# A change to a kernel

A Trainium2 kernel in Tile for eight cores. Each change is traced through the code before it is run; then its result is given, and at the end why.

## The inputs

From the reference program:

~~~python
D_MODEL = 1024
BATCH = 1
SEQ = 2048
DEPTH = 1
HEAD_DIM = 64
A_HEADS = 6
A_WIDTH = A_HEADS * HEAD_DIM
GMLP_CHUNK = 128
POOL_WINDOWS = (2, 4, 8, 16)
B_GROUPS = len(POOL_WINDOWS)
B_GROUP_DIM = 64
B_WIDTH = B_GROUPS * B_GROUP_DIM
DILATED_CONFIGS = ((128, 1), (512, 4), (2048, 16))
C_HEADS_PER_GROUP = 2
C_GROUPS = len(DILATED_CONFIGS)
C_HEADS = C_GROUPS * C_HEADS_PER_GROUP
C_WIDTH = C_HEADS * HEAD_DIM
C_OUT_WIDTH = C_HEADS_PER_GROUP * HEAD_DIM
MIX_WIDTH = A_WIDTH + B_WIDTH + C_WIDTH
IN_WIDTH = 2 * A_WIDTH + B_WIDTH + 3 * C_WIDTH
OUT_WIDTH = A_WIDTH + B_WIDTH + C_OUT_WIDTH
N_BUCKETS = 32
MAX_DISTANCE = 1024
MEM_LEN = 256
X_HEADS = 4
X_HEAD_DIM = D_MODEL // X_HEADS
D_FF = 128 * ((8 * D_MODEL // 3 + 127) // 128)
CONV_WIDTH = 3
EPS = 1e-6
NEG_INF = -1e30
kernel_name = "hybrid_gmlp_pool_dilated_encoder"
~~~

The reference program's inputs, by name, type and shape, before any split over the cores:

~~~text
x: bfloat16 [1, 2048, 1024]
mem: bfloat16 [1, 256, 1024]
rel_table: bfloat16 [32, 6]
mem_norm_g: bfloat16 [1024]
norm_mix_g: bfloat16 [1, 1024]
w_in: bfloat16 [1, 1024, 2176]
b_in: bfloat16 [1, 2176]
gmlp_v_g: bfloat16 [1, 6, 64]
gmlp_w_s: bfloat16 [1, 6, 128, 128]
gmlp_b_s: bfloat16 [1, 6, 128]
pool_w: bfloat16 [1, 4, 64, 64]
pool_b: bfloat16 [1, 4, 64]
pool_scale: bfloat16 [1, 256]
w_out: bfloat16 [1, 768, 1024]
b_out: bfloat16 [1, 1024]
norm_mem_g: bfloat16 [1, 1024]
xattn_w_q: bfloat16 [1, 1024, 1024]
xattn_w_kv: bfloat16 [1, 1024, 2048]
xattn_w_o: bfloat16 [1, 1024, 1024]
xattn_b_o: bfloat16 [1, 1024]
norm_ffn_g: bfloat16 [1, 1024]
ffn_w_up: bfloat16 [1, 1024, 5632]
ffn_b_up: bfloat16 [1, 5632]
ffn_conv_w: bfloat16 [1, 3, 5632]
ffn_conv_b: bfloat16 [1, 5632]
ffn_w_down: bfloat16 [1, 2816, 1024]
ffn_b_down: bfloat16 [1, 1024]
final_norm_g: bfloat16 [1024]
~~~

## The kernel

This version passes the check below.

~~~python
import contextlib
import functools
import math
import numpy as np
import ml_dtypes
from concourse import mybir
import concourse.bass as bass
from concourse.libnrt import TRN2_NUM_CORES_PER_NODE, PhysicalAddress, get_dma_mask_from_physical, logical_to_physical_core_id
BF = mybir.dt.bfloat16
F32 = mybir.dt.float32
HF = mybir.dt.float16
ACT = mybir.ActivationFunctionType
ALU = mybir.AluOpType
AX = mybir.AxisListType
GROUPS = [list(range(8))]
EPS = 1e-6
NEG = -1e30
FT = 22
SYNC = mybir.DependencyInfo(mybir.DependencyClass.Sync, mybir.DependencyReason.DATA)
def input_shard_spec():
    return {"x": (None, ("core_a", "core_b", "hbm"), None)}
def _bucket(rel):
    nb = 16
    ret = (rel > 0).astype(np.int32) * nb
    n = np.abs(rel)
    large = 8 + (np.log(np.maximum(n, 1) / 8) / math.log(1024 / 8) * 8).astype(np.int32)
    large = np.minimum(large, nb - 1)
    return ret + np.where(n < 8, n, large)
TW = (640, 320, 144)
T0 = (0, 640, 960)
def _onehot(g, c=0):
    first = (-320, -128, -15 - 16 * c)[g]
    delta = np.arange(TW[g]) + first
    ok = np.abs(delta) <= 64
    b = _bucket(delta * (1, 4, 16)[g])
    idx = np.arange(TW[g])
    out = np.zeros((33, TW[g]), np.float32)
    out[b[ok], idx[ok]] = 1.0
    out[32, idx[~ok]] = NEG
    return out
@functools.cache
def _route(node, phys):
    at = [logical_to_physical_core_id(lg, node, trn_type="TRN2") for lg in range(TRN2_NUM_CORES_PER_NODE)]
    lg = at.index(phys)
    first = lg - lg % 8
    root = at[first]
    masks = [get_dma_mask_from_physical(p, root) for p in at[first:first + 8]]
    return lg % 8, root, masks[lg % 8], sum(bin(m).count("1") for m in masks)
def _percore():
    out = np.zeros((8, 128, 40), np.float32)
    wins = (2, 4, 8, 16)
    pos = np.arange(2048)
    for c in range(8):
        for t in range(2):
            for half in range(2):
                w = wins[2 * t + half]
                cnt = np.clip(pos + w // 2, 0, 2048) - np.clip(pos - w // 2, 0, 2048)
                corr = 1.0 / cnt
                rows = slice(64 * half, 64 * half + 64)
                out[c, rows, 8 * t:8 * t + 8] = corr[256 * c:256 * c + 8]
                out[c, rows, 16 + 8 * t:24 + 8 * t] = corr[256 * c + 248:256 * c + 256]
        out[c, :, 32] = NEG if c == 0 else 0.0
        out[c, :, 33] = NEG if c == 7 else 0.0
        out[c, :, 34] = 0.0 if c == 0 else 1.0
        out[c, :, 35] = 0.0 if c == 7 else 1.0
        out[c, :, 36] = -1.0 if c == 0 else 0.0
        out[c, :, 37] = -1.0 if c == 7 else 0.0
        for half in range(2):
            out[c, 64 * half:64 * half + 64, 38] = 1.0 / wins[half]
            out[c, 64 * half:64 * half + 64, 39] = 1.0 / wins[2 + half]
    return out
def kernel(tc, ins, outs):
    nc = tc.nc
    V, S, P, T = nc.vector, nc.scalar, nc.gpsimd, nc.tensor
    pid = nc.partition_id()
    ident_d = nc.inline_tensor(np.eye(128).astype(ml_dtypes.bfloat16), name="ident_c")
    oh_s = np.concatenate([_onehot(0), _onehot(1)], 1).astype(ml_dtypes.bfloat16)
    oh_c = np.stack([_onehot(2, c) for c in range(8)]).astype(ml_dtypes.bfloat16)
    onehot_d = nc.inline_tensor(oh_s, name="onehot_c")
    onehot2_d = nc.inline_tensor(oh_c, name="onehot2_c")
    percore_d = nc.inline_tensor(_percore(), name="percore_c")
    def after(inst, *deps):
        for d in deps:
            tc.add_manual_dep(inst.ins, d.ins.name, SYNC, reason="order")
        return inst
    es = contextlib.ExitStack()
    with es:
        one = es.enter_context(tc.tile_pool(name="one", bufs=1))
        ring = es.enter_context(tc.tile_pool(name="ring", bufs=8))
        ntmp = es.enter_context(tc.tile_pool(name="ntmp", bufs=2))
        dram = es.enter_context(tc.tile_pool(name="dram", bufs=1, space=bass.MemoryType.DRAM))
        ps = es.enter_context(tc.psum_pool(name="ps", bufs=4))
        ps2s = contextlib.ExitStack()
        ps2 = ps2s.enter_context(tc.psum_pool(name="ps2", bufs=2))
        def bank(dt=F32):
            return ps.tile([128, 512 if dt == F32 else 1024], dt, name="bank", tag="bank")
        def bank2():
            return ps2.tile([128, 2, 512], F32, name="bank2", tag="bank2")
        mixes = contextlib.ExitStack()
        mix = mixes.enter_context(tc.tile_pool(name="mix", bufs=1))
        tmp = mixes.enter_context(tc.tile_pool(name="tmp", bufs=2))
        ENG = mybir.EngineType
        order = contextlib.ExitStack()
        order.enter_context(tc.manual_schedule(engines={ENG.PE, ENG.Activation, ENG.DVE, ENG.Pool, ENG.SP}))
        def vrow(name):
            return ins[name][:].flatten().rearrange("(r c) -> r c", c=128)
        warm = mix.tile([128, 512], BF, name="warm")
        V.memset(warm[:], 1.0)
        tabx = mix.tile([33, 6], BF, name="tabx")
        V.memset(tabx[:], 1.0)
        ident = one.tile([128, 128], BF, name="ident")
        S.dma_start(out=ident[:], in_=ident_d[:, :])
        x = ins["x"][0]
        xb = mix.tile([128, 2, 1024], BF, name="xb")
        for t in range(2):
            nc.sync.dma_start(out=xb[:, t, :], in_=x[128 * t:128 * t + 128, :])
        rowsA = mix.tile([25, 128], BF, name="rowsA")
        S.dma_start(out=rowsA[0:8, :], in_=vrow("norm_mix_g"))
        S.dma_start(out=rowsA[8:25, :], in_=vrow("b_in"))
        w_in = ins["w_in"][0].rearrange("(k p) c -> p k c", p=128)
        def load_win(c0, n, dep=()):
            w = ring.tile([128, 8, 512], BF, name="wr", tag="wr")
            after(nc.sync.dma_start(out=w[:, :, 0:n], in_=w_in[:, :, c0:c0 + n]), *dep)
            return w
        w_k = load_win(1408, 384)
        w_v = load_win(1792, 384)
        w_q = load_win(1024, 384)
        w_z = load_win(768, 256)
        oh = mix.tile([33, 1104], BF, name="oh")
        S.dma_start(out=oh[:, 0:960], in_=onehot_d[:, :])
        P.dma_start(out=tabx[0:32, :], in_=ins["rel_table"][:, :])
        P.dma_start(out=oh[:, 960:1104], in_=onehot2_d[bass.ds(pid, 1), :, :].rearrange("o p c -> (o p) c"))
        pc = one.tile([128, 40], F32, name="pc")
        P.dma_start(out=pc[:], in_=percore_d[bass.ds(pid, 1), :, :].rearrange("o p c -> (o p) c"))
        offs = {}
        rowsC = mix.tile([31, 128], BF, name="rowsC")
        r = 0
        cdma = []
        for nm, n in (("gmlp_v_g", 3), ("pool_b", 2), ("pool_scale", 2), ("mem_norm_g", 8), ("norm_mem_g", 8), ("norm_ffn_g", 8)):
            offs[nm] = (r, r + n)
            cdma.append((rowsC[r:r + n, :], vrow(nm)))
            r += n
        for o, i in cdma[:4]:
            P.dma_start(out=o, in_=i)
        kvb0 = mix.tile([128, 10, 2, 2, 64], HF, name="kvb0")
        kvb1 = mix.tile([128, 2, 11, 256], HF, name="kvb1")
        kvb2 = mix.tile([128, 2, 8, 256], HF, name="kvb2")
        zxa = mix.tile([128, 10, 2, 2, 8], HF, name="zxa")
        hxa = one.tile([128, 10, 16], HF, name="hxa")
        mall = one.tile([128, 8, 512], HF, name="mall")
        mhalf = one.tile([128, 12], F32, name="mhalf")
        V.memset(mhalf[:], -0.5)
        V.memset(kvb0[:, 0:10:9], 0.0)
        V.memset(zxa[:, 0:10:9], 0.0)
        V.memset(hxa[:, 0:10:9, :], 0.0)
        V.memset(kvb1[:, :, 0, :], 0.0)
        V.memset(kvb1[:, :, 9:11, :], 0.0)
        idh = one.tile([128, 128], HF, name="idh")
        V.tensor_copy(out=idh[:], in_=ident[:])
        cces = contextlib.ExitStack()
        cc = cces.enter_context(tc.collective(replica_groups=GROUPS, shared_outs=[kvb0[:], kvb1[:], kvb2[:], zxa[:], mall[:], hxa[:]], sems=6))
        qblk = [mix.tile([128, 4, 2, 64], HF, name=f"qblk{g}") for g in range(2)]
        qblk.append(mix.tile([128, 4, 4, 2, 16, 4], HF, name="qblk2"))
        for qb in qblk:
            V.memset(qb[:], 0.0)
        def norm_sq(ss, xt, half, n=512):
            junk = ntmp.tile([128, 1024], BF, name="junk", tag="junk", bufs=1)
            S.activation(junk[:, 0:n], xt, ACT.Square, scale=1.0 / 32, accum_out=ss[:, half:half + 1])
        def new_ss():
            return ntmp.tile([128, 2], F32, name="ss", tag="ss", bufs=4)
        def norm_rs(ss, halves=2):
            rs = ntmp.tile([128, 1], F32, name="rs", tag="rs", bufs=4)
            if halves == 2:
                V.scalar_tensor_tensor(rs[:], ss[:, 0:1], EPS, ss[:, 1:2], ALU.add, ALU.add)
            else:
                V.tensor_scalar(rs[:], ss[:, 0:1], EPS, None, ALU.add)
            P.tensor_tensor(rs[:], rs[:], mhalf[:, 0:1], ALU.pow)
            return rs
        def norm_hn(xt, rs):
            h = ntmp.tile([128, 1024], HF, name="hn", tag="hn")
            for kk in range(2):
                V.tensor_scalar(h[:, 512 * kk:512 * kk + 512], xt[:, 512 * kk:512 * kk + 512], rs[:], None, ALU.mult)
            return h
        def norm_tr(h):
            pt = bank(HF)
            ptv = pt[:].rearrange("p (k c) -> p k c", k=8)
            for k in range(8):
                T.transpose(ptv[:, k, :], h[:, 128 * k:128 * k + 128], idh[:])
            return ptv
        def norm_g(ptv, dst, g):
            for kk in range(2):
                sl = slice(4 * kk, 4 * kk + 4)
                V.tensor_tensor(dst[:, sl, :], ptv[:, sl, :], g[:, sl].unsqueeze(2).broadcast_to([128, 4, 128]), ALU.mult)
        pw = bank()
        for _ in range(9):
            T.matmul(pw[:], warm[:, 0:128], warm[:], start=True, stop=True)
        VA = one.tile([128, 25], F32, name="VA")
        pt = bank(BF)
        T.transpose(pt[:, 0:25], rowsA[:], ident[0:25, 0:25])
        V.tensor_copy(out=VA[:], in_=pt[:, 0:25])
        bin_ = VA[:, 8:25]
        hT = mix.tile([128, 8, 256], HF, name="hT")
        sss = [new_ss(), new_ss()]
        rss, hs, pts = [], [], []
        for t in range(2):
            norm_sq(sss[t], xb[:, t, :], 0, 1024)
        for t in range(2):
            rss.append(norm_rs(sss[t], 1))
        for t in range(2):
            hs.append(norm_hn(xb[:, t, :], rss[t]))
        tz = mix.tile([2, 1104], BF, name="tz")
        def dummy(n):
            for _ in range(n):
                T.matmul(pw[:, 0:128], warm[:, 0:128], warm[:, 0:128], start=True, stop=True)
        def tz_rows():
            pb2 = bank2()
            T.matmul(pb2[0:2, 0, :], tabx[:, 0:2], oh[:, 0:512], start=True, stop=True)
            T.matmul(pb2[0:2, 1, 0:128], tabx[:, 0:2], oh[:, 512:640], start=True, stop=True)
            S.copy(tz[:, 0:640], pb2[0:2].rearrange("p a b -> p (a b)")[:, 0:640])
            pb = bank()
            T.matmul(pb[0:2, 0:320], tabx[:, 2:4], oh[:, 640:960], start=True, stop=True)
            S.copy(tz[:, 640:960], pb[0:2, 0:320])
        def tz_core():
            pb = bank()
            T.matmul(pb[0:2, 0:144], tabx[:, 4:6], oh[:, 960:1104], start=True, stop=True)
            S.copy(tz[:, 960:1104], pb[0:2, 0:144])
        tz_rows()
        dummy(6)
        pts.append(norm_tr(hs[0]))
        dummy(4)
        pts.append(norm_tr(hs[1]))
        dummy(10)
        norm_g(pts[0], hT[:, :, 0:128], VA[:, 0:8])
        V.tensor_tensor(hT[:, 0:4, 128:256], pts[1][:, 0:4, :], VA[:, 0:4].unsqueeze(2).broadcast_to([128, 4, 128]), ALU.mult)
        for k in range(4, 8):
            S.activation(hT[:, k, 128:256], pts[1][:, k, :], ACT.Copy, scale=VA[:, k:k + 1])
        def bcast(name, n, c0=0, dep=None):
            t = (one if n == 1024 else mix).tile([128, n], BF, name="bc_" + name)
            after(P.dma_start(out=t[:], in_=bass.AP(tensor=ins[name][:].tensor, offset=c0, ap=[[0, 128], [1, n]])), *([dep] if dep else []))
            return t
        for o, i in cdma[4:]:
            P.dma_start(out=o, in_=i)
        bv = bcast("b_in", 384, 384)
        win0 = mix.tile([128, 2, 6, 64], HF, name="win0")
        kve = mix.tile([128, 2, 2, 64], HF, name="kve")
        kvl = {g: mix.tile([128, 2, 256], HF, name=f"kvl{g}") for g in (1, 2)}
        zt = [mix.tile([128, 272], F32, name=f"z{t}") for t in range(2)]
        ze = mix.tile([128, 2, 2, 8], HF, name="ze")
        def proj(w, c0, n=256):
            pb = bank()
            for k in range(8):
                T.matmul(pb[:, 0:n], w[:, k, c0:c0 + 128], hT[:, k, 0:n], start=k == 0, stop=k == 7)
            return pb
        trig = {}
        for g in (2, 1, 0):
            for v, w in ((0, w_k), (1, w_v)):
                pb = proj(w, 128 * g)
                ci = (1408 if v == 0 else 1792) // 128 + g
                dst = win0[:, v, 1:5, :].rearrange("p a b -> p (a b)") if g == 0 else kvl[g][:, v, :]
                kv_done = S.activation(dst, pb[:, 0:256], ACT.Identity, bias=bin_[:, ci:ci + 1])
                if g == 0:
                    V.tensor_copy(out=kve[:, v], in_=win0[:, v, 1:5:3, :])
                if g == 2 and v == 0:
                    tz_core()
            if g == 2:
                inc = cc.remote_dma_broadcast_einops(kvb2[:], kvl[2][:], remote_sem=cc.sems[0], repeat="R p v f -> S p v R f")
            elif g == 1:
                inc = cc.remote_dma_broadcast_einops(kvb1[:, :, 1:9, :], kvl[1][:], remote_sem=cc.sems[1], repeat="R p v f -> S p v R f")
            else:
                inc = cc.remote_dma_broadcast_einops(kvb0[:, 1:9].rearrange("p r v s c -> p r (v s c)"), kve[:].rearrange("p v s c -> p (v s c)"), remote_sem=cc.sems[2], repeat="R p f -> S p R f")
            trig[g] = kv_trig = cc.last_trigger
        tzd = dram.tile([2, 1104], BF, name="tzd")
        nc.sync.dma_start(out=tzd[:], in_=tz[:])
        bias0 = mix.tile([128, 4, 384], BF, name="bias0")
        bias1 = mix.tile([128, 384], BF, name="bias1")
        tt = tzd[:].tensor
        to = tzd[:].offset
        for h in range(2):
            rows = slice(64 * h, 64 * h + 64)
            base = to + h * 1104
            nc.sync.dma_start(out=bias0[rows, :, :], in_=bass.AP(tensor=tt, offset=base + 4, ap=[[4, 64], [-1, 4], [1, 384]]))
            nc.sync.dma_start(out=bias1[rows, 0:256], in_=bass.AP(tensor=tt, offset=base + 641, ap=[[1, 64], [1, 256]]))
            nc.sync.dma_start(out=bias1[rows, 256:384], in_=bass.AP(tensor=tt, offset=base + 960, ap=[[1, 16], [0, 4], [1, 128]]))
        for i, kb in enumerate((kvb2, kvb1, kvb0)):
            cc.wait_inc(cc.sems[i], inc, acquire=[kb[:]])
        def later(inst):
            return after(inst, kv_trig)
        w_gv = load_win(384, 384, dep=[kv_done])
        w_u = load_win(0, 384, dep=[kv_done])
        for g in (2, 1, 0):
            pb = proj(w_q, 128 * g)
            for h in range(2):
                sl = slice(64 * h, 64 * h + 64)
                bq = bin_[sl, 8 + g:9 + g]
                if g < 2:
                    pv = pb[:, 0:256].rearrange("p (r j) -> p j r", j=4)
                    V.tensor_scalar(qblk[g][sl, :, h, ::-1], pv[sl], bq, 0.125, ALU.add, ALU.mult)
                else:
                    pv = pb[:, 0:256].rearrange("p (i b j) -> p b j i", b=4, j=4)
                    for b in range(4):
                        V.tensor_scalar(qblk[g][sl, :, b, h, ::-1, 3 - b], pv[sl, b], bq, 0.125, ALU.add, ALU.mult)
        qf = [qblk[g][:].rearrange("p j h r -> p j (h r)") for g in range(2)]
        q2 = qblk[2][:].rearrange("p j b h i c -> p j b (h i c)")
        for t in range(2):
            pb = proj(w_z, 128 * t)
            S.activation(zt[t][:, 8:264], pb[:, 0:256], ACT.Identity, bias=bin_[:, 6 + t:7 + t])
            V.tensor_copy(out=ze[:, t, 0, :], in_=zt[t][:, 8:16])
            V.tensor_copy(out=ze[:, t, 1, :], in_=zt[t][:, 256:264])
        zinc = cc.remote_dma_broadcast_einops(zxa[:, 1:9].rearrange("p r t s c -> p r (t s c)"), ze[:].rearrange("p t s c -> p (t s c)"), remote_sem=cc.sems[3], repeat="R p f -> S p R f")
        z_trig = cc.last_trigger
        cc.wait_inc(cc.sems[3], zinc, acquire=[zxa[:]])
        b_out = bcast("b_out", 1024)
        rowsB = mix.tile([88, 3, 128], BF, name="rowsB")
        P.dma_start(out=rowsB[0:44, 0, :], in_=vrow("ffn_b_up"))
        P.dma_start(out=rowsB[44:88, 0, :], in_=vrow("ffn_conv_b"))
        P.dma_start(out=rowsB[0:88, 1, :], in_=vrow("ffn_conv_w")[0:88])
        P.dma_start(out=rowsB[0:44, 2, :], in_=vrow("ffn_conv_w")[88:132])
        wsr = mix.tile([128, 6, 128], BF, name="wsr")
        P.dma_start(out=wsr[:], in_=ins["gmlp_w_s"][0].rearrange("h p q -> p h q"))
        bs = mix.tile([128, 3, 128], BF, name="bs")
        for h in range(2):
            P.dma_start(out=bs[64 * h:64 * h + 64, :, :], in_=bass.AP(tensor=ins["gmlp_b_s"][:].tensor, offset=128 * h, ap=[[0, 64], [256, 3], [1, 128]]))
        wpool = mix.tile([128, 2, 64], BF, name="wpool")
        for h in range(2):
            P.dma_start(out=wpool[64 * h:64 * h + 64, :, :], in_=bass.AP(tensor=ins["pool_w"][:].tensor, offset=4096 * h, ap=[[64, 64], [8192, 2], [1, 64]]))
        k1v = kvb1[:].rearrange("p v r t -> p v (r t)").rearrange("p v (n f) -> p v n f", f=4)
        k2v = kvb2[:].rearrange("p v r t -> p v (r t)").rearrange("p v (n f) -> p v n f", f=16)
        v2 = mix.tile([128, 16, 128], HF, name="v2")
        for q4 in range(2):
            pt = bank(HF)
            for r8 in range(8):
                T.transpose(pt[:, 128 * r8:128 * r8 + 128], k2v[:, 1, :, 8 * q4 + r8], idh[:])
            (S.copy if q4 == 0 else V.tensor_copy)(v2[:, 8 * q4:8 * q4 + 8, :].rearrange("p a b -> p (a b)"), pt[:])
        v1 = mix.tile([128, 8, 128], HF, name="v1")
        pt = bank(HF)
        for j in range(4):
            for m in range(2):
                T.transpose(pt[:, 128 * (2 * j + m):128 * (2 * j + m) + 128], k1v[:, 1, bass.ds(pid * 64 + 128 * m, 128), j], idh[:])
        S.copy(v1[:].rearrange("p a b -> p (a b)"), pt[:])
        V.tensor_copy(out=win0[:, :, 0, :].unsqueeze(1), in_=kvb0[:, bass.ds(pid, 1), :, 1, :])
        V.tensor_copy(out=win0[:, :, 5, :].unsqueeze(1), in_=kvb0[:, bass.ds(pid + 2, 1), :, 0, :])
        w0 = win0[:].rearrange("p v a b -> p v (a b)")
        v0 = mix.tile([128, 3, 128], HF, name="v0")
        pt = bank(HF)
        for m in range(3):
            T.transpose(pt[:, 128 * m:128 * m + 128], w0[:, 1, 128 * m:128 * m + 128], idh[:])
        S.copy(v0[:].rearrange("p a b -> p (a b)"), pt[:, 0:384])
        for c, k in ((0, 32), (320, 33)):
            V.tensor_scalar(bias0[:, :, c:c + 64], bias0[:, :, c:c + 64], pc[:, k:k + 1], None, ALU.add)
        for c, k in ((0, 32), (128, 33)):
            V.tensor_scalar(bias1[:, c:c + 64], bias1[:, c:c + 64], pc[:, k:k + 1], None, ALU.add)
        yT = mix.tile([128, 6, 256], HF, name="yT")
        yc = yT[:, 5, :].rearrange("p (r j) -> p j r", j=4)
        at = {}
        mark = {}
        def scores(j):
            sp = bank2()
            mark[j] = T.matmul(sp[:, 0, 0:384], ident[:], bias0[:, j, :], start=True, stop=False)
            T.matmul(sp[:, 0, 0:384], qf[0][:, j], w0[:, 0, :], start=False, stop=True)
            T.matmul(sp[:, 1, 0:256], ident[:], bias1[:, 0:256], start=True, stop=False)
            T.matmul(sp[:, 1, 0:256], qf[1][:, j], k1v[:, 0, bass.ds(pid * 64, 256), j], start=False, stop=True)
            T.matmul(sp[:, 1, 256:384], ident[:], bias1[:, 256:384], start=True, stop=False)
            for b in range(4):
                T.matmul(sp[:, 1, 256:384], q2[:, j, b], k2v[:, 0, :, 4 * b + j], start=False, stop=b == 3)
            nm = tmp.tile([128, 1], F32, name="nm", tag="nm")
            V.tensor_reduce(nm[:], sp[:, :, 0:384], AX.XY, ALU.max, negate=True)
            at[j] = (sp, nm)
        def expo(j):
            sp, nm = at[j]
            pe = tmp.tile([128, 2, 384], HF, name="pe", tag="pe")
            l = tmp.tile([128, 1], F32, name="l", tag="l")
            S.activation(pe[:], sp[:, :, 0:384], ACT.Exp, bias=nm[:], accum_out=l[:])
            pe = pe[:].rearrange("p a b -> p (a b)")
            V.reciprocal(l[:], l[:])
            V.tensor_scalar(pe, pe, l[:], None, ALU.mult)
            at[j] = pe
        def trans(j, copy=S.copy):
            pe = at[j]
            pt = bank(HF)
            for m in range(6):
                T.transpose(pt[:, 128 * m:128 * m + 128], pe[:, 128 * m:128 * m + 128], idh[:])
            pT = tmp.tile([128, 6, 128], HF, name="pT", tag="pT")
            copy(pT[:].rearrange("p a b -> p (a b)"), pt[:, 0:768])
            at[j] = pT
        def values(j):
            pT = at[j]
            po = bank()
            for m in range(3):
                T.matmul(po[:, 0:128], v0[:, m, :], pT[:, m, :], start=m == 0, stop=False)
            for m in range(2):
                T.matmul(po[:, 0:128], v1[:, 2 * j + m, :], pT[:, 3 + m, :], start=False, stop=False)
            for b in range(4):
                T.matmul(po[:, 3 - b:128:4], v2[:, 4 * b + j, :], pT[:, 5, 3 - b:128:4], start=False, stop=b == 3)
            for h in range(2):
                sl = slice(64 * h, 64 * h + 64)
                V.tensor_copy(out=yc[sl, j, ::-1], in_=po[sl, 64 * h:64 * h + 64])
        zv = mix.tile([128, 2, 384], F32, name="zv")
        vn = mix.tile([128, 2, 384], HF, name="vn")
        ur = mix.tile([128, 3, 256], F32, name="ur", tag="ur")
        uT = mix.tile([128, 3, 256], HF, name="uT")
        def gate_v(t):
            pb = bank()
            for k in range(8):
                T.matmul(pb[:, 0:384], hT[:, k, 128 * t:128 * t + 128], w_gv[:, k, 0:384], start=k == 0, stop=k == 7)
            V.tensor_tensor(zv[:, t, :], pb[:, 0:384], bv[:], ALU.add)
        def gate_u(m):
            pb = proj(w_u, 128 * m)
            V.tensor_scalar(ur[:, m, :], pb[:, 0:256], bin_[:, m:m + 1], None, ALU.add)
        wsT = mix.tile([128, 6, 128], BF, name="wsT")
        def ws_tr():
            pt = bank(BF)
            for h in range(6):
                T.transpose(pt[:, 128 * h:128 * h + 128], wsr[:, h, :], ident[:])
            S.copy(wsT[:].rearrange("p h q -> p (h q)"), pt[:, 0:768])
        VC = one.tile([128, 31], F32, name="VC")
        gvec = {nm: VC[:, a:b] for nm, (a, b) in offs.items()}
        pbs = one.tile([128, 2], F32, name="pbs")
        VB = one.tile([128, 220], F32, name="VB")
        def vec_tr():
            pt = bank(BF)
            T.transpose(pt[:, 0:31], rowsC[:], ident[0:31, 0:31])
            V.tensor_copy(out=VC[:], in_=pt[:, 0:31])
            V.tensor_tensor(pbs[:], gvec["pool_b"], gvec["pool_scale"], ALU.mult)
        def conv_tr():
            pt = bank(BF)
            T.transpose(pt[:, 0:88], rowsB[0:88, 0, :], ident[0:88, 0:88])
            T.transpose(pt[:, 88:176], rowsB[0:88, 1, :], ident[0:88, 0:88])
            T.transpose(pt[:, 176:220], rowsB[0:44, 2, :], ident[0:44, 0:44])
            S.copy(VB[:], pt[:, 0:220])
        pls = {}
        def pool_sums(t):
            z = zt[t]
            V.tensor_copy(out=z[:, 0:8].unsqueeze(1), in_=zxa[:, bass.ds(pid, 1), t, 1, :])
            V.tensor_copy(out=z[:, 264:272].unsqueeze(1), in_=zxa[:, bass.ds(pid + 2, 1), t, 0, :])
            a = tmp.tile([128, 272], F32, name="za", tag="za", bufs=1)
            b = tmp.tile([128, 272], F32, name="zb", tag="zb", bufs=2)
            P.tensor_tensor(a[:, 1:272], z[:, 0:271], z[:, 1:272], ALU.add)
            if t == 0:
                P.tensor_copy(out=b[0:64, 8:264], in_=a[0:64, 8:264])
                P.tensor_tensor(b[64:128, 8:264], a[64:128, 7:263], a[64:128, 9:265], ALU.add)
            else:
                P.tensor_tensor(b[:, 2:271], a[:, 1:270], a[:, 3:272], ALU.add)
                P.tensor_tensor(a[:, 4:269], b[:, 2:267], b[:, 6:271], ALU.add)
                P.tensor_copy(out=b[0:64, 8:264], in_=a[0:64, 8:264])
                P.tensor_tensor(b[64:128, 8:264], a[64:128, 4:260], a[64:128, 12:268], ALU.add)
            pls[t] = b
        def pool_out(t):
            z, b = zt[t], pls[t]
            pl = tmp.tile([128, 256], HF, name="pl", tag="pl")
            e = tmp.tile([128, 16], F32, name="zed", tag="zed")
            V.scalar_tensor_tensor(pl[:], b[:, 8:264], pc[:, 38 + t:39 + t], z[:, 8:264], ALU.mult, ALU.subtract)
            V.tensor_tensor(e[:, 0:8], b[:, 8:16], pc[:, 8 * t:8 * t + 8], ALU.mult)
            V.tensor_tensor(pl[:, 0:8], e[:, 0:8], z[:, 8:16], ALU.subtract)
            V.tensor_tensor(e[:, 8:16], b[:, 256:264], pc[:, 16 + 8 * t:24 + 8 * t], ALU.mult)
            V.tensor_tensor(pl[:, 248:256], e[:, 8:16], z[:, 256:264], ALU.subtract)
            pls[t] = pl
        def pool_mm(t):
            pl = pls[t]
            p0, p1 = bank(), bank()
            for h, pp in ((0, p0), (1, p1)):
                sl = slice(64 * h, 64 * h + 64)
                T.matmul(pp[sl, 0:256], wpool[sl, t, :], pl[sl, :], start=True, stop=True)
                S.activation(yT[sl, 3 + t, :], pp[sl, 0:256], ACT.Identity, bias=pbs[sl, t:t + 1], scale=gvec["pool_scale"][sl, t:t + 1])
        mT = mix.tile([128, 8, 256], HF, name="mT")
        mloc = mix.tile([128, 2, 256], HF, name="mloc")
        mst = {}
        def mem_sq(t):
            ss = mst[t] = new_ss()
            norm_sq(ss, memb[:, t, :], 0, 1024)
        def mem_hn(t):
            mst[t] = norm_hn(memb[:, t, :], norm_rs(mst[t], 1))
        def mem_T(t, on_act):
            ptv = norm_tr(mst[t])
            if on_act:
                for k in range(8):
                    S.activation(mT[:, k, 128 * t:128 * t + 128], ptv[:, k, :], ACT.Copy, scale=gvec["mem_norm_g"][:, k:k + 1])
            else:
                norm_g(ptv, mT[:, :, 128 * t:128 * t + 128], gvec["mem_norm_g"])
        def mem_k():
            pb = bank()
            for k in range(8):
                T.matmul(pb[:, 0:256], wkv[:, k, 0, :], mT[:, k, :], start=k == 0, stop=k == 7)
            S.copy(mloc[:, 0, :], pb[:, 0:256])
        def mem_v():
            pb = bank()
            for t in range(2):
                for k in range(8):
                    T.matmul(pb[:, 128 * t:128 * t + 128], mT[:, k, 128 * t:128 * t + 128], wkv[:, k, 1, :], start=k == 0, stop=k == 7)
            return S.copy(mloc[:, 1, :], pb[:, 0:256])
        vec_tr()
        scores(0)
        memb = mix.tile([128, 2, 1024], BF, name="memb", tag="memb")
        after(nc.sync.dma_start(out=memb[:], in_=ins["mem"][0].rearrange("(t p) d -> p t d", p=128)), mark[0])
        wkv = mix.tile([128, 8, 2, 128], BF, name="wkv")
        w_kv = ins["xattn_w_kv"][0].rearrange("(k p) c -> p k c", p=128)
        for v in range(2):
            after(nc.sync.dma_start(out=wkv[:, :, v, :], in_=w_kv[:, :, bass.ds(pid * 128 + 1024 * v, 128)]), mark[0])
        def load_rows(name, k0, n, pool=ring, tag="wr", dep=None):
            w = pool.tile([128, 4, 1024], BF, name="wr", tag=tag)
            src = ins[name][0].rearrange("(k p) c -> p k c", p=128)
            after(nc.sync.dma_start(out=w[:, 0:n, :], in_=src[:, k0:k0 + n, :]), dep or kv_trig)
            return w
        wo1 = [load_rows("w_out", 0, 4, dep=mark[0]), load_rows("w_out", 4, 2, dep=mark[0])]
        scores(1)
        expo(0)
        expo(1)
        gate_v(0)
        trans(0)
        scores(2)
        gate_v(1)
        wq = []
        for i in range(2):
            w = ring.tile([128, 8, 512], BF, name="wr", tag="wr")
            after(nc.sync.dma_start(out=w[:], in_=ins["xattn_w_q"][0].rearrange("(k p) c -> p k c", p=128)[:, :, 512 * i:512 * i + 512]), mark[2])
            wq.append(w)
        expo(2)
        values(0)
        pool_sums(0)
        pool_sums(1)
        trans(1)
        scores(3)
        mem_sq(0)
        gate_u(0)
        values(1)
        expo(3)
        trans(2)
        mem_hn(0)
        mem_sq(1)
        gate_u(1)
        ws_tr()
        gate_u(2)
        values(2)
        mem_hn(1)
        trans(3, V.tensor_copy)
        xf = one.tile([128, 2, 1024], F32, name="xf")
        for t in range(2):
            P.tensor_tensor(xf[:, t, :], xb[:, t, :], b_out[:], ALU.add)
        s12 = mix.tile([128, 12], F32, name="s12")
        def gate_norm(t):
            s6 = s12[:, 6 * t:6 * t + 6]
            sq = mix.tile([128, 384], F32, name="sq", tag="sq", bufs=2)
            S.activation(sq[:], zv[:, t, :], ACT.Square, scale=0.125)
            V.tensor_reduce(s6, sq[:].rearrange("p (h e) -> p h e", h=6), AX.X, ALU.add)
            V.tensor_scalar(s6, s6, EPS, None, ALU.add)
            P.tensor_tensor(s6, s6, mhalf[:, 0:6], ALU.pow)
        def gate_vn(t):
            V.tensor_tensor(vn[:, t, :].rearrange("p (h e) -> p h e", h=6), zv[:, t, :].rearrange("p (h e) -> p h e", h=6), s12[:, 6 * t:6 * t + 6].unsqueeze(2).broadcast_to([128, 6, 64]), ALU.mult)
        def gate_out(t):
            ts = slice(128 * t, 128 * t + 128)
            pb = bank()
            for hp in range(3):
                for h in range(2):
                    T.matmul(pb[64 * h:64 * h + 64, 128 * hp:128 * hp + 128], vn[:, t, (2 * hp + h) * 64:(2 * hp + h) * 64 + 64], wsT[:, 2 * hp + h, :], start=True, stop=True)
            sg = tmp.tile([128, 3, 128], F32, name="sg", tag="sg", bufs=1)
            for hp in range(3):
                V.scalar_tensor_tensor(sg[:, hp, :], pb[:, 128 * hp:128 * hp + 128], gvec["gmlp_v_g"][:, hp:hp + 1], bs[:, hp, :], ALU.mult, ALU.add)
                P.tensor_tensor(yT[:, hp, ts], sg[:, hp, :], uT[:, hp, ts], ALU.mult)
        def gate_act(t):
            S.activation(zv[:, t, :], zv[:, t, :], ACT.Gelu_apprx_tanh)
            gate_norm(t)
        gate_act(0)
        gate_act(1)
        S.activation(uT[:], ur[:], ACT.Gelu_apprx_tanh)
        mem_T(0, False)
        values(3)
        mem_T(1, True)
        gate_vn(0)
        pool_out(0)
        pool_out(1)
        gate_vn(1)
        pool_mm(0)
        pool_mm(1)
        def rows_mm(pp, lhs, w, t, c, ks, first, last):
            for k in ks:
                T.matmul(pp[c][:], lhs[:, k, 128 * t:128 * t + 128], w[k // 4][:, k % 4, 512 * c:512 * c + 512], start=k == first, stop=k == last)
        def resid(pp, t, c, ss):
            cs = slice(512 * c, 512 * c + 512)
            V.tensor_tensor(xf[:, t, cs], pp[c][:], xf[:, t, cs], ALU.add)
            norm_sq(ss, xf[:, t, cs], c)
        ps2s.close()
        ps3 = es.enter_context(tc.psum_pool(name="ps3", bufs=4))
        def half():
            return ps3.tile([128, 512], F32, name="half", tag="half")
        h2T = one.tile([128, 8, 256], HF, name="h2T")
        ss0, ss1 = new_ss(), new_ss()
        pp0, pp1 = [half(), half()], [half(), half()]
        for c in range(2):
            rows_mm(pp0, yT, wo1, 0, c, (5, 3, 4), 5, 2)
        gate_out(0)
        for c in range(2):
            rows_mm(pp1, yT, wo1, 1, c, (5, 3, 4), 5, 2)
        gate_out(1)
        for c in range(2):
            rows_mm(pp0, yT, wo1, 0, c, (0, 1, 2), 5, 2)
            resid(pp0, 0, c, ss0)
        hn0 = norm_hn(xf[:, 0, :], norm_rs(ss0))
        mem_k()
        m_done = mem_v()
        inc = cc.remote_dma_broadcast_einops(mall[:], mloc[:].rearrange("p a b -> p (a b)"), remote_sem=cc.sems[4], repeat="R p f -> S p R f")
        m_trig = cc.last_trigger
        cc.wait_inc(cc.sems[4], inc, acquire=[mall[:]])
        wo2 = [load_rows("xattn_w_o", 0, 4, dep=m_done), load_rows("xattn_w_o", 4, 4, dep=m_done)]
        for c in range(2):
            rows_mm(pp1, yT, wo1, 1, c, (0, 1, 2), 5, 2)
            resid(pp1, 1, c, ss1)
        pt0 = norm_tr(hn0)
        conv_tr()
        norm_g(pt0, h2T[:, :, 0:128], gvec["norm_mem_g"])
        hn1 = norm_hn(xf[:, 1, :], norm_rs(ss1))
        b_o = bcast("xattn_b_o", 1024, dep=m_done)
        b_down = bcast("ffn_b_down", 1024, dep=m_done)
        fg = bcast("final_norm_g", 1024, dep=m_done)
        for t in range(2):
            P.tensor_tensor(xf[:, t, :], xf[:, t, :], b_o[:], ALU.add)
        bup, cb = VB[:, 0:44], VB[:, 44:88]
        cw = [VB[:, 88 + 44 * i:132 + 44 * i] for i in range(3)]
        cbb = one.tile([128, 44], F32, name="cbb")
        P.tensor_tensor(cbb[:], cw[0], cw[1], ALU.add)
        P.tensor_tensor(cbb[:], cbb[:], cw[2], ALU.add)
        P.tensor_tensor(cbb[:], cbb[:], bup, ALU.mult)
        P.tensor_tensor(cbb[:], cbb[:], cb, ALU.add)
        corr = one.tile([128, 44, 2], F32, name="corr")
        for i, c in ((0, 0), (1, 2)):
            P.tensor_tensor(corr[:, :, i], cw[c], bup, ALU.mult)
            P.tensor_scalar(corr[:, :, i], corr[:, :, i], pc[:, 36 + i:37 + i], None, ALU.mult)
        mixes.close()
        post = es.enter_context(tc.tile_pool(name="post", bufs=1, reuse_waits="tile"))
        tmp = es.enter_context(tc.tile_pool(name="tmp2", bufs=2, reuse_waits="tile"))
        KT = mall[:, :, 0:256]
        VM = mall[:, :, 256:512].rearrange("p r (m c) -> p r m c", m=2)
        qT = post.tile([128, 8, 256], HF, name="qT")
        oT = post.tile([128, 8, 256], HF, name="oT")
        h3T = post.tile([128, 8, 258], HF, name="h3T")
        xa = {}
        def xq(t, mm):
            ts = slice(128 * t, 128 * t + 128)
            pb = bank()
            for m in range(4):
                for k in range(8):
                    T.matmul(pb[:, 128 * m:128 * m + 128], wq[mm][:, k, 128 * m:128 * m + 128], h2T[:, k, ts], start=k == 0, stop=k == 7)
            (S.copy if mm == 0 or t == 1 else V.tensor_copy)(qT[:, 4 * mm:4 * mm + 4, ts], pb[:].rearrange("p (m c) -> p m c", m=4))
        def xscores(t):
            ts = slice(128 * t, 128 * t + 128)
            sps = [half(), half()]
            spv = [sp[:].rearrange("p (h c) -> p h c", h=2) for sp in sps]
            for h in range(4):
                for k in range(2):
                    T.matmul(spv[h // 2][:, h % 2, :], qT[:, 2 * h + k, ts], KT[:, 2 * h + k, :], start=k == 0, stop=k == 1)
            xa[t] = spv
        def xsoft(t):
            spv = xa[t]
            mx = tmp.tile([128, 4], F32, name="mx", tag="mx")
            l4 = tmp.tile([128, 4], F32, name="l4", tag="l4")
            pe = tmp.tile([128, 4, 256], HF, name="pe4", tag="pe4")
            for hh in range(2):
                V.tensor_reduce(mx[:, 2 * hh:2 * hh + 2], spv[hh], AX.X, ALU.max)
            V.tensor_scalar(mx[:], mx[:], -1.0 / 16, None, ALU.mult)
            xa[t] = spv, mx, l4, pe
        def xexp(t):
            spv, mx, l4, pe = xa[t]
            for h in range(4):
                S.activation(pe[:, h, :], spv[h // 2][:, h % 2, :], ACT.Exp, bias=mx[:, h:h + 1], scale=1.0 / 16, accum_out=l4[:, h:h + 1])
        def xscale(t):
            spv, mx, l4, pe = xa[t]
            V.reciprocal(l4[:], l4[:])
            for h in range(4):
                V.tensor_scalar(pe[:, h, :], pe[:, h, :], l4[:, h:h + 1], None, ALU.mult)
            xa[t] = pe
        def xtrans(t):
            pe = xa[t]
            pt = bank(HF)
            for h in range(4):
                for m in range(2):
                    T.transpose(pt[:, 128 * (2 * h + m):128 * (2 * h + m) + 128], pe[:, h, 128 * m:128 * m + 128], idh[:])
            pT = tmp.tile([128, 8, 128], HF, name="pT8", tag="pT8")
            S.copy(pT[:, 0:4].rearrange("p a b -> p (a b)"), pt[:, 0:512])
            V.tensor_copy(out=pT[:, 4:8].rearrange("p a b -> p (a b)"), in_=pt[:, 512:1024])
            return pT
        def xvalues(t, pT, copy=S.copy):
            ts = slice(128 * t, 128 * t + 128)
            for hh in range(2):
                pb = bank()
                for q in range(4):
                    h, e = 2 * hh + q // 2, q % 2
                    for m in range(2):
                        T.matmul(pb[:, 128 * q:128 * q + 128], VM[:, 2 * h + e, m, :], pT[:, 2 * h + m, :], start=m == 0, stop=m == 1)
                (copy if hh == 0 else V.tensor_copy)(oT[:, 4 * hh:4 * hh + 4, ts], pb[:].rearrange("p (m c) -> p m c", m=4))
        xq(0, 0)
        pt1 = norm_tr(hn1)
        norm_g(pt1, h2T[:, :, 128:256], gvec["norm_mem_g"])
        xq(0, 1)
        xq(1, 0)
        xscores(0)
        xsoft(0)
        xexp(0)
        xq(1, 1)
        xscores(1)
        xscale(0)
        xsoft(1)
        pT_0 = xtrans(0)
        xexp(1)
        xvalues(0, pT_0, V.tensor_copy)
        xscale(1)
        hx = post.tile([128, 16], HF, name="hx")
        hxv = hx[:].rearrange("p (k s) -> p k s", s=2)
        pp0, pp1 = [half(), half()], [half(), half()]
        ss0, ss1 = new_ss(), new_ss()
        rows_mm(pp0, oT, wo2, 0, 0, range(8), 0, 7)
        pT_1 = xtrans(1)
        S.activation(mhalf[:, 11:12], mhalf[:, 10:11], ACT.Silu)
        resid(pp0, 0, 0, ss0)
        rows_mm(pp0, oT, wo2, 0, 1, range(4), 0, 7)
        xvalues(1, pT_1)
        rows_mm(pp0, oT, wo2, 0, 1, range(4, 8), 0, 7)
        resid(pp0, 0, 1, ss0)
        hn0 = norm_hn(xf[:, 0, :], norm_rs(ss0))
        rows_mm(pp1, oT, wo2, 1, 0, range(8), 0, 7)
        resid(pp1, 1, 0, ss1)
        rows_mm(pp1, oT, wo2, 1, 1, range(4), 0, 7)
        pt0 = norm_tr(hn0)
        norm_g(pt0, h3T[:, :, 1:129], gvec["norm_ffn_g"])
        V.tensor_copy(out=hxv[:, :, 0:1], in_=h3T[:, :, 1:2])
        rows_mm(pp1, oT, wo2, 1, 1, range(4, 8), 0, 7)
        resid(pp1, 1, 1, ss1)
        hn1 = norm_hn(xf[:, 1, :], norm_rs(ss1))
        w_up = ins["ffn_w_up"][0].rearrange("(k p) (s f) -> p k s f", p=128, s=2)
        gT = post.tile([128, FT, 256], BF, name="gT")
        def load_up(m2):
            wu = ring.tile([128, 8, 2, 256], BF, name="wu", tag="wr")
            for s in range(2):
                after(nc.sync.dma_start(out=wu[:, :, s, :], in_=w_up[:, :, s, 256 * m2:256 * m2 + 256]), m_done if m2 < 4 else h_trig)
            return wu
        wus = [load_up(i) for i in range(4)]
        pre = {}
        def pre_mm(keys, cols):
            for m, s in keys:
                for k in range(8):
                    T.matmul(pre[m, s][:, cols], wus[m // 2][:, k, s, 128 * (m % 2):128 * (m % 2) + 128], h3T[:, k, cols], start=k == 0, stop=k == 7)
        LEFT, RIGHT, EDGES = slice(1, 129), slice(129, 257), slice(0, 258, 257)
        for m, s in ((0, 0), (0, 1), (1, 0)):
            pre[m, s] = bank()[:]
        pre[1, 1], pre[2, 0] = half()[:], half()[:]
        ALLP = list(pre)
        pre_mm(ALLP, LEFT)
        pt1 = norm_tr(hn1)
        norm_g(pt1, h3T[:, :, 129:257], gvec["norm_ffn_g"])
        V.tensor_copy(out=hxv[:, :, 1:2], in_=h3T[:, :, 256:257])
        inc = cc.remote_dma_broadcast_einops(hxa[:, 1:9, :], hx[:], remote_sem=cc.sems[5], repeat="R p f -> S p R f")
        h_trig = cc.last_trigger
        cc.wait_inc(cc.sems[5], inc, acquire=[hxa[:]])
        cces.close()
        for t in range(2):
            P.tensor_tensor(xf[:, t, :], xf[:, t, :], b_down[:], ALU.add)
        pre[2, 1], pre[3, 0] = half()[:], half()[:]
        new = [(2, 1), (3, 0)]
        pre_mm(new, LEFT)
        pre_mm(ALLP + new, RIGHT)
        hxav = hxa[:].rearrange("p r (k s) -> p r k s", s=2)
        V.tensor_copy(out=h3T[:, :, 0:1].rearrange("p k o -> p o k"), in_=hxav[:, bass.ds(pid, 1), :, 1])
        V.tensor_copy(out=h3T[:, :, 257:258].rearrange("p k o -> p o k"), in_=hxav[:, bass.ds(pid + 2, 1), :, 0])
        pre_mm(ALLP + new, EDGES)
        order.close()
        for m in range(FT):
            if m % 2 == 0 and m >= 8:
                wus.append(load_up(m // 2))
            res = []
            for s in range(2):
                if (m, s) in pre:
                    pb = pre[m, s]
                else:
                    pb = (bank if s == 0 else half)()
                    for k in range(8):
                        T.matmul(pb[:, 0:258], wus[m // 2][:, k, s, 128 * (m % 2):128 * (m % 2) + 128], h3T[:, k, :], start=k == 0, stop=k == 7)
                ci = 22 * s + m
                a = tmp.tile([128, 256], F32, name="ca", tag="ca", bufs=4)
                S.activation(a[:], pb[:, 1:257], ACT.Identity, bias=cbb[:, ci:ci + 1], scale=cw[1][:, ci:ci + 1])
                ae = a[:, 0:256:255]
                P.tensor_tensor(ae, ae, corr[:, ci, :], ALU.add)
                V.scalar_tensor_tensor(a[:], pb[:, 0:256], cw[0][:, ci:ci + 1], a[:], ALU.mult, ALU.add)
                a2 = tmp.tile([128, 256], BF, name="ca2", tag="ca2", bufs=4)
                V.scalar_tensor_tensor(a2[:], pb[:, 2:258], cw[2][:, ci:ci + 1], a[:], ALU.mult, ALU.add)
                res.append(a2)
            sl = tmp.tile([128, 256], BF, name="sl", tag="sl")
            S.activation(sl[:], res[0][:], ACT.Silu)
            P.tensor_tensor(gT[:, m, :], sl[:], res[1][:], ALU.mult)
        wd = [load_rows("ffn_w_down", 4 * i, 4 if i < 5 else 2, pool=post, tag=f"wd{i}", dep=h_trig) for i in range(6)]
        out = outs[0][0].rearrange("(r t p) d -> t p r d", r=8, t=2)
        oall = [[ring.tile([128, 4, 1024], BF, name="oall", tag="wr") for _ in range(2)] for _ in range(2)]
        for t in range(2):
            for o in oall[t]:
                (V if t == 0 else P).memset(o[:], 0.0)
        with tc.collective(replica_groups=GROUPS, shared_outs=[o[:] for pair in oall for o in pair], sems=2) as cc:
            for t in range(2):
                ts = slice(128 * t, 128 * t + 128)
                pp = [half(), half()]
                ss = new_ss()
                xg = tmp.tile([128, 1024], F32, name="xg", tag="xg", bufs=1)
                for c in range(2):
                    cs = slice(512 * c, 512 * c + 512)
                    for m in range(FT):
                        T.matmul(pp[c][:], gT[:, m, ts], wd[m // 4][:, m % 4, cs], start=m == 0, stop=m == FT - 1)
                    resid(pp, t, c, ss)
                    V.tensor_tensor(xg[:, cs], xf[:, t, cs], fg[:, cs], ALU.mult)
                rs = norm_rs(ss)
                ob = tmp.tile([128, 1024], BF, name="ob", tag="ob")
                V.tensor_scalar(ob[:, 0:512], xg[:, 0:512], rs[:], None, ALU.mult)
                S.activation(ob[:, 512:1024], xg[:, 512:1024], ACT.Copy, scale=rs[:])
                for arm in tc.SwitchCoreId([mybir.EngineType.Pool], n=256):
                    rank, root, mask, total = _route(arm.node_id_4 & 1, arm.pa.phys)
                    to = PhysicalAddress.from_phys(root)
                    cc.remote_dma(oall[t][rank // 4][:, rank % 4, :], ob[:], remote_sem=cc.sems[t], pid=to.pnc, routing_id=to.rid, dma_engine_mask=mask)
                    if rank == 0:
                        cc.wait_inc(cc.sems[t], total, acquire=[o[:] for o in oall[t]])
                for q in range(2):
                    (nc.sync if q == 0 else S).dma_start(out=out[t][:, 4 * q:4 * q + 4, :], in_=oall[t][q][:])
~~~

## The check

Each version is built for the chip and then run in the instruction-level simulator with its race detector on. The run must end, and the outputs must be finite and agree with the reference within bounds. A version can fail by a data race, a semaphore race, a deadlock, NaN or inf, wrong values, a read of memory that it has not written, or a refusal by the build. The simulator fills memory that was never written with NaN and refuses most reads of bytes that still belong to an earlier tile. Tile gives a tile its slot at its first write; tiles of one tag take their slots in the order in which the code first writes them, while other ready work may be reordered; a deadlock over slots is found when the kernel is built.

## Change 1, to the kernel above

~~~diff
--- before.py
+++ after.py
@@ -785,31 +785,67 @@
             P.tensor_tensor(gT[:, m, :], sl[:], res[1][:], ALU.mult)
         wd = [load_rows("ffn_w_down", 4 * i, 4 if i < 5 else 2, pool=post, tag=f"wd{i}", dep=h_trig) for i in range(6)]
         out = outs[0][0].rearrange("(r t p) d -> t p r d", r=8, t=2)
-        oall = [[ring.tile([128, 4, 1024], BF, name="oall", tag="wr") for _ in range(2)] for _ in range(2)]
-        for t in range(2):
-            for o in oall[t]:
-                (V if t == 0 else P).memset(o[:], 0.0)
-        with tc.collective(replica_groups=GROUPS, shared_outs=[o[:] for pair in oall for o in pair], sems=2) as cc:
-            for t in range(2):
-                ts = slice(128 * t, 128 * t + 128)
-                pp = [half(), half()]
-                ss = new_ss()
-                xg = tmp.tile([128, 1024], F32, name="xg", tag="xg", bufs=1)
-                for c in range(2):
-                    cs = slice(512 * c, 512 * c + 512)
-                    for m in range(FT):
-                        T.matmul(pp[c][:], gT[:, m, ts], wd[m // 4][:, m % 4, cs], start=m == 0, stop=m == FT - 1)
-                    resid(pp, t, c, ss)
-                    V.tensor_tensor(xg[:, cs], xf[:, t, cs], fg[:, cs], ALU.mult)
-                rs = norm_rs(ss)
-                ob = tmp.tile([128, 1024], BF, name="ob", tag="ob")
-                V.tensor_scalar(ob[:, 0:512], xg[:, 0:512], rs[:], None, ALU.mult)
-                S.activation(ob[:, 512:1024], xg[:, 512:1024], ACT.Copy, scale=rs[:])
-                for arm in tc.SwitchCoreId([mybir.EngineType.Pool], n=256):
+        g0 = [ring.tile([128, 4, 1024], BF, name="g0", tag="wr") for _ in range(2)]
+        g1 = [ring.tile([128, 8, 512], BF, name="g1a", tag="wr"), ring.tile([128, 8, 256], BF, name="g1b", tag="wr")]
+        g2 = ring.tile([128, 8, 258], BF, name="g2", tag="wr")
+        gat = g0 + g1 + [g2]
+        for i, o in enumerate(gat):
+            (P if i == 1 else V).memset(o[:], 0.0)
+        ob = tmp.tile([128, 1024], BF, name="ob", tag="ob")
+        xe = tmp.tile([128, 768], BF, name="xe", tag="xe", bufs=1)
+        xl = tmp.tile([128, 258], BF, name="xl", tag="xl", bufs=1)
+        with tc.collective(replica_groups=GROUPS, shared_outs=[o[:] for o in gat], sems=4) as cc, tc.manual_schedule(engines={ENG.PE, ENG.Activation, ENG.DVE, ENG.Pool, ENG.SP}):
+            def send(i, place, src, acq):
+                for arm in tc.SwitchCoreId([ENG.Pool], n=256):
                     rank, root, mask, total = _route(arm.node_id_4 & 1, arm.pa.phys)
                     to = PhysicalAddress.from_phys(root)
-                    cc.remote_dma(oall[t][rank // 4][:, rank % 4, :], ob[:], remote_sem=cc.sems[t], pid=to.pnc, routing_id=to.rid, dma_engine_mask=mask)
-                    if rank == 0:
-                        cc.wait_inc(cc.sems[t], total, acquire=[o[:] for o in oall[t]])
-                for q in range(2):
-                    (nc.sync if q == 0 else S).dma_start(out=out[t][:, 4 * q:4 * q + 4, :], in_=oall[t][q][:])
+                    cc.remote_dma(place(rank), src, remote_sem=cc.sems[i], pid=to.pnc, routing_id=to.rid, dma_engine_mask=mask)
+                    if rank == 0 and acq:
+                        for j, tiles in acq:
+                            cc.wait_inc(cc.sems[j], total, acquire=[o[:] for o in tiles])
+            def down(t, lo, n, ss, i):
+                cs = slice(lo, lo + n)
+                pb = half()
+                for m in range(FT):
+                    T.matmul(pb[:, 0:n], gT[:, m, 128 * t:128 * t + 128], wd[m // 4][:, m % 4, cs], start=m == 0, stop=m == FT - 1)
+                V.tensor_tensor(xf[:, t, cs], pb[:, 0:n], xf[:, t, cs], ALU.add)
+                norm_sq(ss, xf[:, t, cs], i, n)
+            def gain(dst, t, lo, n):
+                V.tensor_tensor(dst, xf[:, t, lo:lo + n], fg[:, lo:lo + n], ALU.mult)
+            ss = new_ss()
+            xg = tmp.tile([128, 1024], F32, name="xg", tag="xg", bufs=1)
+            for c in range(2):
+                down(0, 512 * c, 512, ss, c)
+                gain(xg[:, 512 * c:512 * c + 512], 0, 512 * c, 512)
+            rs = norm_rs(ss)
+            V.tensor_scalar(ob[:, 0:608], xg[:, 0:608], rs[:], None, ALU.mult)
+            S.activation(ob[:, 608:1024], xg[:, 608:1024], ACT.Copy, scale=rs[:])
+            send(0, lambda r: g0[r // 4][:, r % 4, :], ob[:], [])
+            ss = ntmp.tile([128, 3], F32, name="ss3", tag="ss3", bufs=1)
+            down(1, 0, 512, ss, 0)
+            gain(xe[:, 0:512], 1, 0, 512)
+            send(1, lambda r: g1[0][:, r, :], xe[:, 0:512], [(0, g0)])
+            for q in range(2):
+                nc.sync.dma_start(out=out[0][:, 4 * q:4 * q + 4, :], in_=g0[q][:])
+            down(1, 512, 256, ss, 1)
+            gain(xe[:, 512:768], 1, 512, 256)
+            V.scalar_tensor_tensor(ss[:, 0:1], ss[:, 0:1], EPS, ss[:, 1:2], ALU.add, ALU.add)
+            send(2, lambda r: g1[1][:, r, :], xe[:, 512:768], [])
+            down(1, 768, 256, ss, 2)
+            gain(xg[:, 768:1024], 1, 768, 256)
+            rs = xl[:, 256:258].bitcast(F32)
+            V.tensor_tensor(rs, ss[:, 0:1], ss[:, 2:3], ALU.add)
+            P.tensor_tensor(rs, rs, mhalf[:, 0:1], ALU.pow)
+            V.tensor_scalar(xl[:, 0:256], xg[:, 768:1024], rs, None, ALU.mult)
+            send(3, lambda r: g2[:, r, :], xl[:], [(1, [g1[0]]), (2, [g1[1]]), (3, [g2])])
+            nc.sync.dma_start(out=out[1][:, :, 768:1024], in_=g2[:, :, 0:256])
+            def rscale(r):
+                return g2[:, r, 256:258].bitcast(F32)
+            for r in range(8):
+                V.tensor_scalar(g1[1][:, r, :], g1[1][:, r, :], rscale(r), None, ALU.mult)
+            nc.sync.dma_start(out=out[1][:, :, 512:768], in_=g1[1][:])
+            for r in range(4):
+                V.tensor_scalar(g1[0][:, r, :], g1[0][:, r, :], rscale(r), None, ALU.mult)
+                S.activation(g1[0][:, 4 + r, :], g1[0][:, 4 + r, :], ACT.Copy, scale=rscale(4 + r))
+            nc.sync.dma_start(out=out[1][:, 0:4, 0:512], in_=g1[0][:, 0:4, :])
+            S.dma_start(out=out[1][:, 4:8, 0:512], in_=g1[0][:, 4:8, :])
~~~

### Trace

1. Hunk by hunk, in order.
 - `oall` (four ring tiles) becomes `g0` (two of [128,4,1024]), `g1` ([128,8,512] and [128,8,256]) and `g2` ([128,8,258]), all on tag `wr`. The memsets are on V, except tile 1 on P.
 - `ob`, `xe` (1536 B) and `xl` (516 B) are taken from `tmp`.
 - The collective goes from 2 semaphores to 4, and a `manual_schedule` on five engines is added.
 - `send` keeps the core switch but takes the place, source and acquire list as arguments.
 - `down` and `gain` replace the row loop. Row half t=1 goes in pieces of 512, 256 and 256 columns.
 - The t=1 scale travels as fp32 inside `xl[:, 256:258]`, and the receiver multiplies `g1` by it.
 - The output DMAs are split into six.

2. Ring slots. `bufs=8`, and the slot is 8192 B: `wu` is 8·2·256·2 = 8192, `g0` 8192, `g1a` 8192, `g1b` 4096, `g2` 4128. None enlarges the slot. Eleven `wu` tiles precede them, so the last eight allocations are `wus[3]`..`wus[10]`. The five new tiles take the slots of `wus[3]`..`wus[7]`, which m = 6..15 read. Could a memset block its own releasers? The memsets stand after `order.close()` and before the new manual region, so other ready work may pass them, and the releasers depend on none of them. First writes follow code order. No cycle forms.

3. Space. `one` comes to 31456 B, `ring` 65536, and `ntmp` 6400 plus 32 for `ss3`. `post` is 4096+4096+4128+32+11264+49152 = 72768. `tmp2` was 23680 (`ob` still two slots of 2048) and gains 1536+544. The sum is 201952 B against about 208 KiB usable (224 KiB less the 16 KiB descriptor scratch). The mix phase grows by only the 32 B of `ss3`. There is room.

4. PSUM. `down` calls `half()` five times on four slots: two for t=0, three for t=1. The fifth first write waits for the first bank's V read, which stands earlier in V's order. Each group starts with m=0 `start=True` and stops at m=21, alone in its bank. `ps` and `ps3` hold four banks each, eight in all.

5. Shapes. `send(1)`: `g1[0][:, r, :]` is [128,512] and `xe[:, 0:512]` matches. `send(2)`: 256 against 512:768, match. `send(3)`: 258 against `xl[:]`, match. Output: `out[1][:, :, 768:1024]` takes 8×256 from `g2[:, :, 0:256]`, 512:768 comes from `g1[1]`, and 0:512 from the two halves of `g1[0]`. Each destination element of t=1 is written once. `out[0]` takes q=0,1 as before.

6. Alignment of the bitcast. `xl[:, 256:258]` starts at byte 512. `g2[:, r, 256:258]` starts at r·516+512: 512 for r=0, 2576 for r=4, 4124 for r=7, all multiples of 4. Row lengths 516 and 4128 divide by 4. The Trainium skill (SBUF page) asks a start at a multiple of the element size, and this holds. The [P,1] fp32 operand is legal as a V scalar and as an ACT scale.

7. Arithmetic. `norm_sq` uses scale 1/32, so each column of `ss` holds a sum of squares/1024. The three pieces cover 512+256+256 = 1024 columns. `ss[:,0:1]` becomes s0+EPS+s1, then `rs` = that + s2, then the power −0.5 from `mhalf[:, 0:1]`, which still holds −0.5 (only column 11 is overwritten by the Silu warm-up). `xl[:, 0:256]` is scaled locally. Columns 0:768 are sent as xf·fg in bf16 and multiplied at the root, giving one further bf16 rounding, about 2^-9 relative. That is a small loss.

8. Writers before readers. `xe[:, 0:512]` is written by the first t=1 `gain` before `send(1)`, and 512:768 before `send(2)`. `xl` is complete: V writes 0:256, and V then P write 256:258 before `send(3)`. Every element of `g2`, columns 256:258 included, is memset to zero, so non-root cores multiply zero by zero.

9. Reuse of `xg`. For t=0, V reads 0:608 and S reads 608:1024; later V writes 768:1024. Is S's read ordered before that write? Same tile, overlapping bytes, different engines: the tracker puts the semaphore there. While `xe[:, 0:512]` is being sent, V writes 512:768, which are other bytes.

10. Semaphores. Each send i increments only `cc.sems[i]`, and eight cores give `total`. Rank 0 waits on sem 0 inside `send(1)`, and on 1, 2 and 3 inside `send(3)`. Could an increment meet the wrong wait? One stream per semaphore and one full-count wait each, so no. Completion is not FIFO per issuing engine, per the skill's DMA page; each stream is waited for separately, which respects this.

11. Deadlock across cores. Root's Pool stops in `send(1)` for sem 0; the other cores reach `send(0)` with no wait on the root after entry. Then the root stops in `send(3)` after its own remote DMA, and ranks 1..7 reach `send(3)` with no waits. On the root, `P.tensor_tensor(... pow)` sits behind the sem 0 wait and ahead of the final wait, and feeds only `send(3)`. On SP, the `g0` DMAs wait for the sem 0 acquire and the rest stand behind `send(3)`. PE and V work for t=1 needs no Pool result before `rs`. No loop closes.

12. The receiver's scaling. After the acquires of `g1[0]`, `g1[1]` and `g2`, V scales eight slices of `g1[1]`, then r=0..3 of `g1[0]`; S scales 4..7. The SP DMA reads 0:4 (V's) and the ACT DMA reads 4:8 (S's own). Each tile dependency is visible, and the acquire is a write that follows the remote data.

13. Bytes of the scale seen as bf16. `xl` is a bf16 tile, so the remote DMA carries the low half of an fp32 whose bits may form a bf16 NaN pattern. The DMA copies bytes without a cast, arithmetic reads them only through the fp32 view, and the output DMA stops at column 256. Whether the simulator inspects copied bf16 words for finiteness is not in the printed lines; this remains a risk.

14. Weighing. No certain fault was found. The riskiest new access is `rscale(r)` on `g2`; the acquire of `g2` on sem 3 orders it and the memset covers the other cores. The forecast is a pass, with the bf16-carried scale and the core switch within a manual schedule as the residual doubts.

Verdict before the run: it passes the check (chance of passing: 69 in 100).

### Result

The version produced NaN or inf.

~~~text
concourse.bass_interp.WorkerFailure: Worker process crashed during simulation: 3 (exit code 1), 5 (exit code 1)
Worker 3 raised bass_rust.NonfiniteError: xl_2250 has 1 nan elements, 0.0030281007751937986%
(The other workers' errors are in this exception's `raised`, and on stderr.)
~~~

## Trying a fix

Step 13 found this fault: `xl_2250` is the [128,258] bf16 tile, and 1 NaN among its 33024 elements is the reported 0.003028%. Likely a half of the fp32 scale is that element. As long as `xl` is sent as bf16, the scale needs finite bf16 words there.

~~~diff
--- before.py
+++ after.py
@@ -834,12 +834,16 @@
             down(1, 768, 256, ss, 2)
             gain(xg[:, 768:1024], 1, 768, 256)
-            rs = xl[:, 256:258].bitcast(F32)
-            V.tensor_tensor(rs, ss[:, 0:1], ss[:, 2:3], ALU.add)
+            rs = ss[:, 2:3]
+            V.tensor_tensor(rs, ss[:, 0:1], rs, ALU.add)
             P.tensor_tensor(rs, rs, mhalf[:, 0:1], ALU.pow)
+            V.tensor_copy(out=xl[:, 256:257], in_=rs)
+            V.tensor_tensor(xl[:, 257:258], rs, xl[:, 256:257], ALU.subtract)
             V.tensor_scalar(xl[:, 0:256], xg[:, 768:1024], rs, None, ALU.mult)
             send(3, lambda r: g2[:, r, :], xl[:], [(1, [g1[0]]), (2, [g1[1]]), (3, [g2])])
             nc.sync.dma_start(out=out[1][:, :, 768:1024], in_=g2[:, :, 0:256])
+            rsc = tmp.tile([128, 8], F32, name="rsc", tag="rsc", bufs=1)
+            V.tensor_tensor(rsc[:], g2[:, :, 256], g2[:, :, 257], ALU.add)
             def rscale(r):
-                return g2[:, r, 256:258].bitcast(F32)
+                return rsc[:, r:r + 1]
             for r in range(8):
                 V.tensor_scalar(g1[1][:, r, :], g1[1][:, r, :], rscale(r), None, ALU.mult)
~~~

The last two columns become the scale rounded to bf16 and its remainder, both finite, and the receiver adds them in fp32 with error near 2^-17. The 516-byte row and all DMA shapes stay. `rsc` adds 32 bytes to 201952, well under about 208 KiB, and zeroed `g2` serves the other cores. The main risk is a fault in the semaphores or the manual schedule that the early crash hid. Chance of passing: 80 in 100.

The patched version passed the check.

The run confirms that the split scale passes the whole check, with the remote sends and the manual schedule kept. It was not run on a chip. The patch quiets the check more than it mends a result: the bytes sent before already carried the exact scale. It gives up that exactness and adds a copy, a subtraction, an addition and the 32-byte `rsc`. The sender's and the receiver's hunks were not tested apart.

## Why change 1 failed

The patched version computes columns 0:256 of `xl` from the same values and passed, so the NaN lay in the two scale columns. The half in question can only be the low one. The upper half carries the exponent of a finite fp32, while the low half is an arbitrary word, a bf16 NaN in 254 of 65536 patterns. The rule comes from the message: bf16 words are judged as bf16. Before the change `ob` carried only rounded bf16 results, and `rs` stayed in an F32 tile.

Only the simulator's check objects. A chip would carry the scale unchanged: the DMA moves equal dtypes without a cast, and the scale is read only as fp32.

The trace in hindsight. Step 13 named the mechanism but left open whether the simulator inspects such words, and step 14 forecast a pass. The odds could be counted: 254/65536 per word over 128 partitions is about 0.5 bad words per core, about 4 over eight cores if the low bits are spread evenly. That made a NaN pattern in some core very likely, so the doubt belonged ahead of the pass.

Steps 10 and 11 also misread the waits. "Root's Pool stops in `send(1)`" is false: `cc.wait_inc` here executes nothing and holds no engine, and this core's later accesses to the acquired tiles wait for the count. For the same reason the `pow` on Pool does not sit "behind the sem 0 wait". Step 11 is also wrong that the PE work for t=1 needs no Pool result before `rs`: its matmuls read `gT`, which `P.tensor_tensor(gT[:, m, :], sl[:], res[1][:], ALU.mult)` writes. The t=0 matmuls already wait for those writes, so this closes no loop. The conclusion of no deadlock survives, since the waits that step 11 put on the root's Pool are not there, and the patched version ran to its end.

To carry over. When an fp32 value is written through a bitcast into a tile declared bf16 and those words are then read or sent as bf16, count how often its low half reads as a bf16 NaN or inf, because this simulator checks such words as bf16. A finite scale sent as its bf16 rounding plus the bf16 remainder stays finite in both words, unless it is so large that it rounds to a bf16 inf, at the price of a small rounding error.
